# A change to a kernel

A Trainium2 kernel in Tile. Each change is traced through the code before it is run; then its result is given, and at the end why.

## The inputs

From the reference program:

~~~python
D_MODEL = 2048
BATCH = 1
SEQ = 512
DEPTH = 1
DEC_BATCH = 8
DEC_SEQ = 8
PAST_LEN = 2048
PAGE_SIZE = 128
N_HEADS = 16
HEAD_DIM = 64
KV_HEADS = 4
Q_PER_KV = N_HEADS // KV_HEADS
ATT_WIDTH = N_HEADS * HEAD_DIM
KV_WIDTH = KV_HEADS * HEAD_DIM
CMP_BLOCK = 32
SEL_BLOCK = 64
CMP_PER_SEL = SEL_BLOCK // CMP_BLOCK
N_SEL = 16
WINDOW = 512
Q_BLOCK = 128
SCALE = HEAD_DIM ** -0.5
D_RNN = 1024
RNN_BLOCKS = 16
RNN_BLOCK_DIM = D_RNN // RNN_BLOCKS
CONV_W = 4
LRU_C = 8.0
IN_SIZES = (ATT_WIDTH, 6 * KV_WIDTH, 3 * N_HEADS, ATT_WIDTH, D_RNN, D_RNN, D_MODEL, D_MODEL)
IN_COLS = 2 * ATT_WIDTH + 6 * KV_WIDTH + 3 * N_HEADS + 2 * D_RNN + 2 * D_MODEL
EPS = 1e-6
NEG = -1e30
TINY = 1e-30
kernel_name = 'nsa_rglru_gated_hybrid_step'
~~~

The reference program's inputs, by name, type and shape:

~~~text
x_prompt: float32 [1, 512, 2048]
x_sample: float32 [8, 8, 2048]
cache_cmp: float32 [1, 160, 128, 2, 4, 64]
cache_sel: float32 [1, 160, 128, 2, 4, 64]
cache_win: float32 [1, 8, 512, 2, 4, 64]
state_h: float32 [1, 8, 1024]
state_conv: float32 [1, 8, 3, 1024]
page_table: int32 [8, 16]
norm_g: float32 [1, 2048]
w_in: float32 [1, 2048, 9776]
q_norm_g: float32 [1, 64]
k_norm_g: float32 [1, 3, 64]
w_cmp: float32 [1, 32, 2, 64]
conv_w: float32 [1, 4, 1024]
conv_b: float32 [1, 1024]
w_rg: float32 [1, 16, 64, 64]
b_rg: float32 [1, 1024]
w_ig: float32 [1, 16, 64, 64]
b_ig: float32 [1, 1024]
lru_lambda: float32 [1, 1024]
w_att_out: float32 [1, 1024, 2048]
w_rnn_out: float32 [1, 1024, 2048]
w_out: float32 [1, 2048, 2048]
~~~

## The kernel

This version passes the check below. Parts that the changes do not touch are left out, as marked.

~~~python
from contextlib import ExitStack
import numpy as np
import concourse.bass as bass
import concourse.tile as tile
from concourse import mybir
from concourse.bass import ds
from concourse._compat import with_exitstack
F = mybir.dt.float32
R = mybir.dt.float32r
I32 = mybir.dt.int32
AF = mybir.ActivationFunctionType
OP = mybir.AluOpType
AX = mybir.AxisListType
VLAG = 4
KEPT = 3
NORM = 15
BASE = 2.0
SQS = 4
TURN = 5
WARM = 9
KEEP = 5, 3, 3, 2, 1
KB, KS, KO = 2, 2, 0
FULL = (0, 1)
CF, PG = 18, 25
YSTD = 4
SCH = 22, 38, 66, 5
D = 2048
SEQ = 512
DB = 8
DT = 8
NT = 576
HF = 288
KG = 4
HD = 64
RNN = 1024
NPAGE = 16
NPOOL = 160
NEG = -1e30
TINY = 1e-30
EPS = 1e-6
CST = {}
def _constants():
    cols, at = [], 0
    def add(name, a):
        nonlocal at
        a = np.asarray(a, np.float32).reshape(128, -1)
        CST[name] = (at, a.shape[1])
        cols.append(a)
        at += a.shape[1]
    p = np.arange(128)
    f = np.arange(128)
# ... lines 52 to 69 left out
CONST = _constants()
PAR = {}
for _n, _w in (("ng", 16), ("gq", 1), ("gk0", 1), ("gk12", 1), ("cw", 32), ("cb", 8), ("bga", 8), ("bgb", 8), ("lam", 8)):
    PAR[_n] = (sum(w for _, w in PAR.values()), _w)
NPAR = sum(w for _, w in PAR.values())
def column_tiles():
    off = dict(q=0, kv=1024, gn=2560, ga=2608, rx=3632, rg=4656, gma=5680, gmr=7728)
    def kv(br, s, g):
        return off["kv"] + ((br * 2 + s) * KG + g) * HD + np.arange(HD)
    tiles = [(("gn",), off["gn"] + np.arange(48))]
# ... lines 80 to 97 left out
def nsa_rglru_step(ctx, tc, a, o):
    nc = tc.nc
    T, V, A, G, S = nc.tensor, nc.vector, nc.scalar, nc.gpsimd, nc.sync
    PS = bass.MemoryType.PSUM
    ctx.enter_context(tc.manual_schedule())
    cp = ctx.enter_context(tc.tile_pool(name="cp", bufs=1))
    wp = ctx.enter_context(tc.tile_pool(name="wp", bufs=1))
    xp = ctx.enter_context(tc.tile_pool(name="xp", bufs=1))
    ep = ctx.enter_context(tc.tile_pool(name="ep", bufs=1))
    ps = ctx.enter_context(tc.tile_pool(name="ps", bufs=1, space=PS))
    dp = ctx.enter_context(tc.tile_pool(name="dp", bufs=1, space=bass.MemoryType.DRAM))
    banks = {"g": 2, "s": 2, "t": 2, "o": 1, "m": 1}
    current = {tag: [] for tag in banks}
    def bank(tag):
        t = ps.tile([128, 512], F, tag=tag, name=tag, bufs=banks[tag])
        current[tag] = (current[tag] + [t])[-banks[tag]:]
        return t
    def held_bank(tag, t):
        assert any(t is u for u in current[tag]), tag
        return t
    cqs = ExitStack()
    cq = cqs.enter_context(tc.tile_pool(name="cq", bufs=1))
    par = cp.tile([128, NPAR], F, name="par")
    cst = cq.tile([128, CONST.shape[1]], F, name="cst")
    wcs = cq.tile([128, 4, 32], F, name="wcs")
    wcp = cq.tile([128, 32], F, name="wcp")
    pt_sb = cq.tile([1, DB * NPAGE], I32, name="pt_sb")
    def C(name):
        at, n = CST[name]
        return cst[:, at:at + n]
    def P(name, i=0):
        return par[:, PAR[name][0] + i:PAR[name][0] + i + 1]
    ident = C("ident")
    tg_d = {(w, j): dp.tile([128, NT], F, name=f"tg_{w}_{j}") for w in range(2) for j in range(16)}
    sg_d = {j: dp.tile([128, NT], F, name=f"sg_{j}") for j in range(8)}
    ot_d = {g: dp.tile([128, 2, 512], F, name=f"ot_{g}") for g in range(KG)}
    kc_d = {b: dp.tile([128, 4, 64], F, name=f"kc_{b}") for b in range(KEPT, DB)}
    m_d = {k: dp.tile([128, NT], F, name=f"m_{k}") for k in range(16)}
    gs_d = dp.tile([48, 64], F, name="gs_d")
    tiles = []
# ... lines 138 to 141 left out
    AHEAD = 3
# ... lines 143 to 151 left out
    slots, wunits, unit_of = [], [], {}
# ... lines 153 to 174 left out
    WRAW, WHL = 2, 3
    raw, whl = {}, {}
    def w_load(k):
        if k >= len(wunits):
            return
        n, u, _ = wunits[k]
        if tiles[n][0][0] == "Y":
            return
        t = wp.tile([128, 8, 128], F, tag="raw", name="raw", bufs=WRAW)
        S.dma_start(t, tiles[n][2][u])
        raw[k] = t
    def w_high(k):
        n, u, _ = wunits[k]
        hi = wp.tile([128, 8, 128], R, tag="whi", name="whi", bufs=WHL)
        lo = wp.tile([128, 8, 128], R, tag="wlo", name="wlo", bufs=WHL)
        A.activation(hi, raw[k], AF.Copy)
        whl[n, u] = (hi, lo)
    def w_low(k):
        n, u, _ = wunits[k]
        hi, lo = whl[n, u]
        V.tensor_sub(lo, raw.pop(k), hi.bitcast(F))
    def w_split(k):
        w_high(k)
        w_low(k)
    def etile(name):
        return ep.tile([128, NT], F, tag="e", name=name, bufs=5)
# ... lines 201 to 204 left out
    ap = att.enter_context(tc.tile_pool(name="ap", bufs=1))
    st = ExitStack()
    stp = st.enter_context(tc.tile_pool(name="stp", bufs=1))
    xsum = stp.tile([128, NT], F, name="xsum")
    warm = stp.tile([128, 1], F, name="warm")
    busy = stp.tile([128, 512], R, name="busy")
# ... lines 211 to 214 left out
    def keep_busy(n):
        for i in range(n):
            T.matmul(idle, busy[:, :128], busy, start=True, stop=True)
    keep_busy(WARM)
    gn_raw, gnw = [], []
    for u in range(2):
        gn_raw.append(stp.tile([128, 8, 48], F, name=f"gnr{u}"))
        gnw.append(stp.tile([128, 8, 112], R, name=f"gnw{u}"))
        G.memset(gnw[u][:, :, 48:64].bitcast(F), 0.0)
    def gn_split(u):
        A.activation(gnw[u][:, :, :48], gn_raw[u], AF.Copy)
        V.tensor_sub(gnw[u][:, :, 64:], gn_raw[u], gnw[u][:, :, :48].bitcast(F))
    ones = stp.tile([128, 128], F, name="ones")
    G.memset(ones, 1.0)
    sqs = [stp.tile([128, NT], F, tag="sq", name="sq", bufs=3) for _ in range(3)]
    xs = {}
    for c in range(8):
        xs[c] = stp.tile([128, 2, NT], F, name="xs", tag="xs", bufs=8)
# ... lines 233 to 242 left out
    def square(c):
        for b in range(2):
            if c + b == 0:
                A.activation(xsum, xs[0][:, 0], AF.Square)
                continue
            sq = sqs[(2 * c + b) % 3]
            A.activation(sq, xs[c][:, b], AF.Square)
            V.tensor_add(xsum, xsum, sq)
    def x_scale(k):
        x = xs[k // 2][:, k % 2]
        V.scalar_tensor_tensor(x, x, P("ng", k), rstd, OP.mult, OP.mult)
    def x_turn(k):
        x = xs[k // 2][:, k % 2]
        xh[k] = xp.tile([128, NT], R, tag="xh", name="xh", bufs=16)
        xl[k] = xp.tile([128, NT], R, tag="xl", name="xl", bufs=16)
        A.activation(xh[k], x, AF.Copy)
        V.tensor_sub(xl[k], x, xh[k].bitcast(F))
    for c in range(8):
        for b in range(2):
            k = 2 * c + b
            x = xs[c][:, b]
            xh[k] = xp.tile([128, NT], R, tag="xh", name="xh", bufs=16)
            xl[k] = xp.tile([128, NT], R, tag="xl", name="xl", bufs=16)
            A.activation(xh[k], x, AF.Copy, scale=P("ng", k))
            V.scalar_tensor_tensor(xl[k], x, P("ng", k), xh[k].bitcast(F), OP.mult, OP.subtract)
            if k in (0, 7):
                gn_split(k // 7)
# ... lines 270 to 276 left out
    rstd = cp.tile([128, NT], F, name="rstd")
    e2 = cq.tile([128, NT], F, name="e2")
    e2t = cq.tile([128, 4], F, name="e2t")
    gq8 = cp.tile([128, 1], F, name="gq8")
    V.tensor_scalar_mul(gq8, P("gq"), 0.125)
    def x_mean(h):
        hs = slice(h * HF, h * HF + HF)
        b = bank("m")
        T.matmul(b[:, :HF], ones, xsum[:, hs], start=True, stop=True)
        V.tensor_scalar(rstd[:, hs], b[:, :HF], 1.0 / D, EPS, op0=OP.mult, op1=OP.add)
    def x_norm():
        V.tensor_scalar_mul(e2, rstd, EPS)
        b = bank("m")
        for i in range(4):
            T.matmul(b[:, 2 * i:2 * i + 2], xsum[:, i * 128:i * 128 + 128], ones[:, :2], start=True, stop=True)
        V.tensor_scalar(e2t, b[:, :8].rearrange("p (i two) -> p i two", two=2)[:, :, 0], EPS / D, EPS * EPS,
                        op0=OP.mult, op1=OP.add)
        A.activation(rstd, rstd, AF.Sqrt)
        for h in range(2):
            hs = slice(h * HF, h * HF + HF)
            at(NORM + h, lambda hs=hs: V.reciprocal(rstd[:, hs], rstd[:, hs]), True)
    pp = {"stack": ExitStack()}
    later, behind = {}, {}
    def at(slot, fn, last=False):
        (behind if last else later).setdefault(slot, []).append(fn)
    now = [0]
    gT = ap.tile([128, 4, 48], F, name="gT")
    gR = ap.tile([128, 3, DB], F, name="gR")
    zs = ap.tile([128, 2, 4, 64], F, name="zs")
    kn = ap.tile([128, 2, 2, 64], F, name="kn")
    vn = ap.tile([128, 2, 2, 64], F, name="vn")
    osm = cp.tile([128, 8, 64], F, name="osm")
    VB = 2
    K, Q, VV, KC, VC, RQ = {}, {}, {}, {}, {}, {}
    zk = {}
    def store(fn, delay=2):
        at(now[0] + delay, fn)
    held = {}
    def evac(kind, h, b):
        hs = slice(h * HF, h * HF + HF)
        z = b[:, :HF]
        name = kind[0]
# ... lines 319 to 328 left out
                def sigmoids():
                    V.tensor_mul(t[:48], t[:48], rstd[:48])
                    A.activation(t[:48], t[:48], AF.Tanh, scale=0.5)
                    V.tensor_scalar(t[:48], t[:48], 0.5, 0.5, op0=OP.mult, op1=OP.add)
                at(NORM + 2, sigmoids)
                def gates():
                    m = bank("m")
                    for i in range(4):
                        T.transpose(m[:, i * 48:i * 48 + 48], t[:48, i * 128:i * 128 + 128], ident[:48, :48])
                    V.tensor_copy(gT.rearrange("p i c -> p (i c)"), m[:, :192])
                at(NORM + 4, gates)
                def rows():
                    S.dma_start(gs_d, t[:48, 512:576])
                    for br in range(3):
                        S.dma_start(gR[:, br, :], gs_d[br * 16:br * 16 + 16, :].rearrange("g (t b) -> (g t) b", b=8))
                at(NORM + 4, rows)
        elif name in ("c", "v"):
# ... lines 346 to 359 left out
            if name == "v":
                def vt():
                    for br in range(2):
                        V.tensor_copy(vn[(g % 2) * 64:(g % 2) * 64 + 64, g // 2, br, :], t[br * 64:br * 64 + 64, 512:576])
                    m = bank("t")
                    for k in range(4):
                        T.transpose(m[:, k * 128:k * 128 + 128], t[:, k * 128:k * 128 + 128], ident)
                    v = ap.tile([128, 4, 2, 2, 64], R, tag="v", name="v", bufs=VB)
                    src = m.rearrange("p (k br d) -> p k br d", k=4, br=2)
                    A.activation(v[:, :, :, 0, :], src, AF.Copy)
                    V.tensor_sub(v[:, :, :, 1, :], src, v[:, :, :, 0, :].bitcast(F))
                    VV[g] = v
                at(now[0] + after, vt)
            else:
                def comp():
# ... lines 375 to 378 left out
                    def total():
                        cc = ap.tile([128, 16], F, tag="cc", name="cc", bufs=2)
                        V.tensor_reduce(cc, pr[:, :512].rearrange("p (n j) -> p n j", j=32), axis=AX.X, op=OP.add)
                        def square():
                            sq = ap.tile([128, 16], F, tag="sq16", name="sq16", bufs=2)
                            A.activation(sq, cc, AF.Square)
                            held["cc"] = (cc, sq)
                        at(now[0] + 1, square)
                    at(now[0] + 1, total)
                at(now[0] + after, comp)
        elif name == "k":
            g = kind[1]
            if h == 0:
                held["k"] = ap.tile([128, NT], F, tag="kt", name="kt", bufs=1)
                held["ksq"] = ap.tile([128, NT], F, tag="ksq", name="ksq", bufs=1)
# ... lines 394 to 396 left out
            def ms():
                m = bank("m")
                T.matmul(m[:, :HF], C("bones"), sq[:, hs], start=True, stop=True)
                if g == 0:
                    V.scalar_tensor_tensor(sq[:, hs], m[:, :HF], 1.0 / HD, e2[:, hs], OP.mult, OP.add)
                else:
                    V.tensor_scalar(sq[:, hs], m[:, :HF], 1.0 / HD, EPS, op0=OP.mult, op1=OP.add)
            at(now[0] + 2, ms)
        elif name == "q":
            g, rp = kind[1], kind[2]
            n0 = min(SEQ - h * HF, HF)
            if h == 0:
                for hl in range(2):
                    Q[g, rp * 2 + hl] = ap.tile([128, SEQ], R, tag="q", name="q", bufs=8)
                held["qsq"] = etile("qsq")
            sq = held["qsq"]
            ts = slice(h * HF, h * HF + n0)
            for hl in range(2):
                q = Q[g, rp * 2 + hl]
                me, other = slice(hl * 64, hl * 64 + 64), slice(64 - hl * 64, 128 - hl * 64)
                A.activation(q[me, ts], b[me, :n0], AF.Copy, scale=gq8[me])
                V.scalar_tensor_tensor(q[other, ts], b[me, :n0], gq8[me], q[me, ts].bitcast(F), OP.mult, OP.subtract)
            A.activation(sq[:, ts], b[:, :n0], AF.Square)
            if h == 1:
# ... lines 421 to 427 left out
                def msq():
                    if rp == 0:
                        held["rq"] = ap.tile([128, 4, 4], F, tag="rq", name="rq", bufs=2)
# ... lines 431 to 459 left out
        elif name == "rx":
            c = kind[1]
            if h == 0:
                xr = rp_["p"].tile([128, 608], F, tag="xr", name="xr", bufs=2)
# ... lines 464 to 487 left out
        elif name == "ua":
# ... lines 489 to 492 left out
            if h == 0:
                mh[j] = xp.tile([128, NT], R, tag="xh", name="mh", bufs=16)
                ml[j] = xp.tile([128, NT], R, tag="xl", name="ml", bufs=16)
# ... lines 496 to 505 left out
    def norms(g):
# ... lines 507 to 520 left out
        def small():
# ... lines 522 to 524 left out
            kc2 = pp["p"].tile([128, 32], R, tag="kc2", name="kc2", bufs=2)
            kc = pp["p"].tile([128, 16], F, tag="kc", name="kc", bufs=2)
            lo = slice(0, 64)
            V.scalar_tensor_tensor(kc[lo], cc[lo], P("gk0")[lo], sq[lo], OP.mult, OP.mult)
            for hl in range(2):
                d = slice(hl * 64, hl * 64 + 64)
                A.activation(kc2[d, 0:16], kc[lo], AF.Copy)
            for hl in range(2):
                d = slice(hl * 64, hl * 64 + 64)
                V.tensor_sub(kc2[d, 16:32], kc[lo], kc2[lo, 0:16].bitcast(F))
            KC[g] = kc2
        def root(h):
            hs = slice(h * HF, h * HF + HF)
            V.reciprocal(v[:, hs], v[:, hs])
            V.scalar_tensor_tensor(k[:, hs], k[:, hs], P("gk12"), v[:, hs], OP.mult, OP.mult)
            if h == 1:
                store(lambda: S.dma_start(o["kv"][2 * KG + g], k))
        def split(br):
            me = slice(br * 64, br * 64 + 64)
            V.tensor_copy(kn[(g % 2) * 64:(g % 2) * 64 + 64, g // 2, br, :], k[me, 512:576])
            kh = pp["a"].tile([128, SEQ], R, tag="k", name="kh", bufs=4)
            kl = pp["a"].tile([128, SEQ], R, tag="k", name="kl", bufs=4)
            other = slice(64 - br * 64, 128 - br * 64)
            A.activation(kh[me], k[me, :SEQ], AF.Copy)
            A.activation(kh[other], k[me, :SEQ], AF.Copy)
            V.tensor_sub(kl[me], k[me, :SEQ], kh[me].bitcast(F))
            V.tensor_sub(kl[other], k[me, :SEQ], kh[me].bitcast(F))
            K[g, br] = (kh, kl)
        for n, f in enumerate((small, lambda: root(0), lambda: root(1), lambda: split(0), lambda: split(1), lambda: ready.add(g))):
            if n in FULL:
# ... lines 555 to 557 left out
    VCB = []
    for i in range(2):
        vc = ap.tile([128, 2, 64], R, name=f"vc{i}")
        G.memset(vc.bitcast(F), 0.0)
        VCB.append(vc)
    pc = ap.tile([128, 4, 128], F, name="pc")
# ... lines 564 to 576 left out
    CE = {}
    def c_first(g):
# ... lines 579 to 583 left out
        e = pp["p"].tile([128, 4, 4, 16], F, tag="ce", name="ce", bufs=1)
        sm = pp["p"].tile([128, 2, 4, 4], F, tag="csm", name="csm", bufs=2)
# ... lines 586 to 597 left out
    def c_second(g):
        e, sm = CE[g]
        e3, m3 = e.rearrange("p i r n -> p (i r) n"), sm.rearrange("p k i r -> p k (i r)")
        vis = C("vis").rearrange("p (i n) -> p i n", i=4)
        for i in range(4):
            V.tensor_mul(e[:, i], e[:, i], vis[:, i, None, :].to_broadcast([128, 4, 16]))
        V.tensor_reduce(m3[:, 1], e3, axis=AX.X, op=OP.add)
        V.tensor_scalar_max(m3[:, 1], m3[:, 1], TINY)
        V.reciprocal(m3[:, 1], m3[:, 1])
        V.tensor_mul(sm[:, 1], sm[:, 1], gT[:, :, g * 4:g * 4 + 4])
    def p_scores(x, part):
        g, i, br = x.g, x.i, x.br
        qs = slice(i * 128, i * 128 + 128)
        n = (i + 1) * 128
        rq = RQ[g]
        if br == 0:
# ... lines 614 to 618 left out
            return
        kh, kl = K[g, br - 1]
        z = C("z")[:, 384 - i * 128:512]
        sm = pp["p"].tile([128, 4, 2], F, tag="sm", name="sm", bufs=8)
        r0 = part * 2
        for r in (r0, r0 + 1):
            s = bank("s")
            T.matmul(s[:, :n], Q[g, r][:, qs], kh[:, :n], start=True, stop=False)
            T.matmul(s[:, :n], Q[g, r][:, qs], kl[:, :n], start=False, stop=True)
            p = pp["a"].tile([128, 512], F, tag="p", name="p", bufs=6)
            x.P[r] = p
# ... lines 630 to 635 left out
        def scale():
            V.reciprocal(sm[:, 3], sm[:, 2])
            V.tensor_mul(sm[:, 3], sm[:, 3], gT[:, i, br * 16 + g * 4 + r0:br * 16 + g * 4 + r0 + 2])
            for r in (r0, r0 + 1):
                p = x.P[r]
                G.tensor_scalar(p[:, :n], p[:, :n], sm[:, 3, r - r0:r - r0 + 1], 1.0, op0=OP.mult, op1=OP.mult)
        scales.append(scale)
    def p_turn(x, kt):
        t = bank("t")
        for r in range(4):
            src = pc[:, r, :] if x.br == 0 else x.P[r][:, kt * 128:kt * 128 + 128]
            T.transpose(t[:, r * 128:r * 128 + 128], src, ident)
        pt = pp["a"].tile([128, 2, 512], R, tag="pt", name="pt", bufs=3)
        hi, lo = pt[:, 0], pt[:, 1]
        A.activation(hi, t, AF.Copy)
        V.tensor_sub(lo, t, hi.bitcast(F))
        x.T = getattr(x, "T", {})
        x.T[kt] = (hi, lo)
    obank, scales = {}, []
    def p_out(x, kt):
# ... lines 656 to 660 left out
        v = VC[g].rearrange("p h d -> p (h d)") if br == 0 else VV[g][:, kt, br - 1].rearrange("p h d -> p (h d)")
        T.matmul(ob, v, hi, start=br == 0, stop=False)
        T.matmul(ob, v, lo, start=False, stop=br == 2 and kt == i)
        if br == 2 and kt == i:
            tmp = etile("ot")[:64, :512]
            A.activation(tmp, ob[64:128, :], AF.Copy)
            res = pp["p"].tile([128, 2, 128], F, tag="ores", name="ores", bufs=2)
            for par_ in range(2):
                def pick(t):
                    return t.rearrange("p (rp par q) -> p rp par q", rp=2, par=2)[:, :, par_, :]
                V.tensor_add(res[par_ * 64:par_ * 64 + 64], pick(ob[0:64, :]), pick(tmp[:, :]))
            store(lambda: S.dma_start(ot_d[g][:, :, i * 128:i * 128 + 128], res), 1)
    def prompt_steps():
# ... lines 674 to 678 left out
        while ic < len(blocks) or pend:
            moved = False
            for f in scales:
                f()
# ... lines 683 to 697 left out
                    p_scores(x, part)
                    ia += 1
                    moved = True
                    if part == x.parts - 1:
                        done_at[k] = step
            step += 1
            yield moved
    def live(k, cur):
        if cur >= len(pgroups):
            return True
        if pgroups[k].br:
            return sum(len(pgroups[j].P) for j in range(cur, k + 1)) <= 4
        return cur > k - 3
    def q_sample():
        sq = ap.tile([128, NT], F, tag="ksq", name="qsq", bufs=1)[:, :512]
        z2 = zs.rearrange("p c r t -> p (c r t)")
        A.activation(sq, z2, AF.Square)
        def mean():
            m = bank("m")
            T.matmul(m, C("bones"), sq, start=True, stop=True)
            V.tensor_scalar(sq, m, 1.0 / HD, EPS, op0=OP.mult, op1=OP.add)
            A.activation(sq, sq, AF.Sqrt)
        def root(h):
            hs = slice(h * 256, h * 256 + 256)
            V.reciprocal(sq[:, hs], sq[:, hs])
            V.scalar_tensor_tensor(z2[:, hs], z2[:, hs], gq8, sq[:, hs], OP.mult, OP.mult)
        for n, f in enumerate((mean, lambda: root(0), lambda: root(1))):
            at(now[0] + 1 + n, f)
    def q_batch(x):
        x.q = pp["s"].tile([128, 192], F, tag="qb", name="qb", bufs=1)
        G.memset(x.q, 0.0)
        for c in range(2):
            for gl in range(2):
                me = slice(gl * 64, gl * 64 + 64)
                off = c * 128 + gl * 32
                V.tensor_copy(x.q[me, off:off + 32].rearrange("p (r t) -> p r t", t=8), zs[me, c, :, x.b:64:8])
        x.qh = pp["s"].tile([128, 192], R, tag="qh", name="qh", bufs=2)
        x.ql = pp["s"].tile([128, 192], R, tag="ql", name="ql", bufs=2)
        A.activation(x.qh, x.q, AF.Copy)
        V.tensor_sub(x.ql, x.q, x.qh.bitcast(F))
    class Batch:
        pass
    batches = [Batch() for _ in range(DB)]
    for b, x in enumerate(batches):
        x.b = b
        x.P, x.T, x.V, x.K, x.cr = {}, {}, {}, {}, {}
    ids = {}
    def page(b, n, use):
        if n == 0:
            _, ids[use] = nc.values_load_multi_w_load_instructions(
                pt_sb[0:1, b * NPAGE:(b + 1) * NPAGE], [mybir.EngineType.SP], min_val=0, max_val=NPOOL - 1,
                skip_runtime_bounds_check_because="the table holds pages of this pool")
        return ids[use][n]
    def c_load(x, n):
        t = pp["p"].tile([128, 4, 128], F, tag="cr", name="cr", bufs=3)
        S.dma_start(t, a["cmp"][ds(page(x.b, n, "c"), 1)].rearrange("o p c f -> p (o c) f"))
        x.cr[n] = t
    def c_weigh(x, n):
        v = x.cr[n].rearrange("p c (n j) -> p c n j", j=32)
        G.tensor_tensor(v, v, wcs[:, :, None, :].to_broadcast([128, 4, 4, 32]), op=OP.mult)
    def c_reduce(x, n):
        if n == 0:
            x.kvx = pp["a"].tile([128, 4, 80], F, tag="skvx", name="skvx", bufs=3)
        v = x.cr.pop(n).rearrange("p c (n j) -> p c n j", j=32)
        V.tensor_reduce(x.kvx[:, :, 8 + n * 4:12 + n * 4], v, axis=AX.X, op=OP.add)
        if n == 15 and x.b >= KEPT:
            S.dma_start(kc_d[x.b], x.kvx[:, :, 8:72])
    def c_fetch(x):
        if x.b >= KEPT:
            x.kvx = pp["a"].tile([128, 4, 80], F, tag="skvx", name="skvx", bufs=3)
            S.dma_start(x.kvx[:, :, 8:72], kc_d[x.b])
    def c_square(x):
        x.sq = pp["s"].tile([128, 2, 64], F, tag="ssq", name="ssq", bufs=2)
        A.activation(x.sq, x.kvx[:, 0:2, 8:72], AF.Square)
        for c, new in ((0, kn), (2, vn)):
            for br in range(2):
                G.tensor_copy(x.kvx[:, c:c + 2, br * 72:br * 72 + 8], new[:, :, br, x.b:64:8])
    def c_norm(x):
        sq = x.sq
        m = bank("m")
        T.matmul(m[:, :128], C("bones"), sq.rearrange("p c n -> p (c n)"), start=True, stop=True)
        x.m = m
    def c_root(x):
        sq, m = x.sq, held_bank("m", x.m)
        V.tensor_scalar(sq.rearrange("p c n -> p (c n)"), m[:, :128], 1.0 / HD, EPS, op0=OP.mult, op1=OP.add)
        A.activation(sq, sq, AF.Sqrt)
    def c_keys(x):
        V.reciprocal(x.sq, x.sq)
        V.scalar_tensor_tensor(x.kvx[:, 0:2, 8:72], x.kvx[:, 0:2, 8:72], P("gk0"), x.sq, OP.mult, OP.mult)
    def s_scores(dst, x, k):
        for c in range(2):
            T.matmul(dst, x.q[:, c * 64:c * 64 + 128], k(c), start=c == 0, stop=c == 1)
    def x_scores(x):
        m = bank("m")
        s_scores(m[:, :80], x, lambda c: x.kvx[:, c, :])
        x.m = m
    def x_exp(x):
        m = held_bank("m", x.m)
        x.e = pp["s"].tile([128, 80], F, tag="se", name="se", bufs=3)
        x.sm = pp["s"].tile([128, 24], F, tag="ssm", name="ssm", bufs=3)
        sm = x.sm
        V.tensor_add(x.e[:, 0:8], m[:, 0:8], C("snew"))
        V.tensor_add(x.e[:, 72:80], m[:, 72:80], C("snew"))
        V.tensor_reduce(sm[:, 0:1], m[:, 8:72], axis=AX.X, op=OP.max, negate=True)
        A.activation(x.e[:, 8:72], m[:, 8:72], AF.Exp, bias=sm[:, 0:1], accum_out=sm[:, 1:2])
    def x_prob(x):
        sm = x.sm
        V.tensor_scalar_max(sm[:, 1:2], sm[:, 1:2], TINY)
        V.reciprocal(sm[:, 1:2], sm[:, 1:2])
        V.tensor_scalar_mul(x.e[:, 8:72], x.e[:, 8:72], sm[:, 1:2])
    def x_sum(x):
        m = bank("m")
        T.matmul(m[:, :64], C("rsum"), x.e[:, 8:72], start=True, stop=True)
        x.m = m
    def x_select(x):
        m = held_bank("m", x.m)
        imp = pp["s"].tile([128, 32], F, tag="imp", name="imp", bufs=2)
        v8 = pp["s"].tile([128, 2, 8], F, tag="v8", name="v8", bufs=2)
        V.tensor_reduce(imp, m[:, :64].rearrange("p (n two) -> p n two", two=2), axis=AX.X, op=OP.add)
        V.memset(imp[:, 0:32:31], -2.0)
        V.max(v8[:, 0], imp)
        V.match_replace(imp, v8[:, 0], imp, -2.0)
        V.max(v8[:, 1], imp)
        V.memset(v8[:, 1, 5:8], -2.0)
        V.match_replace(imp, v8[:, 1], imp, -2.0)
        x.bias = pp["s"].tile([128, 32], F, tag="sbias", name="sbias", bufs=2)
        V.tensor_scalar(x.bias, imp, -1.5, NEG, op0=OP.is_gt, op1=OP.mult)
        V.tensor_scalar_mul(x.e[:, 8:72], x.e[:, 8:72], gR[:, 0, x.b:x.b + 1])
    kraw, vraw = {}, {}
    def k_load(x, n):
        t = ap.tile([128, 2, 256], F, tag="q", name="kr", bufs=8)
        if n < 8:
            for k in range(2):
                S.dma_start(t[:, :, k * 128:k * 128 + 128],
                            a["selk"][ds(page(x.b, 2 * n + k, "k"), 1)].rearrange("o p c f -> p (o c) f"))
        else:
            S.dma_start(t, a["wink"][x.b, :, :, (n - 8) * 256:(n - 8) * 256 + 256])
        kraw[x.b, n] = t
    def v_load(x, n):
        t = ap.tile([128, 2, 256], F, tag="q", name="vr", bufs=8)
        if n < 8:
            for k in range(2):
                S.dma_start(t[:, k], a["selv"][ds(page(x.b, 2 * n + k, "v"), 1)].rearrange("o p f -> p (o f)"))
        else:
            S.dma_start(t, a["winv"][x.b, :, (n - 8) * 2:(n - 8) * 2 + 2])
        vraw[x.b, n] = t
    def k_split(x, n):
        t = kraw.pop((x.b, n))
        kh = pp["s"].tile([128, 2, 256], R, tag="skh", name="skh", bufs=KB)
        kl = pp["s"].tile([128, 2, 256], R, tag="skl", name="skl", bufs=KB)
        A.activation(kh, t, AF.Copy)
        G.tensor_tensor(kl, t, kh.bitcast(F), op=OP.subtract)
        x.K[n] = kh, kl
    def k_scores(x, n):
        if n % 2 == 0:
            x.s = bank("s")
        kh, kl = x.K.pop(n)
        dst = x.s[:, n % 2 * 256:n % 2 * 256 + 256]
        for c in range(2):
            q = slice(c * 64, c * 64 + 128)
            T.matmul(dst, x.qh[:, q], kh[:, c, :], start=c == 0, stop=False)
            T.matmul(dst, x.ql[:, q], kh[:, c, :], start=False, stop=False)
            T.matmul(dst, x.qh[:, q], kl[:, c, :], start=False, stop=c == 1)
    def k_max(x, n2):
        s, sm = held_bank("s", x.s), x.sm
        p = pp["s"].tile([128, 512], F, tag="p2", name="sp", bufs=2) if (x.b * 5 + n2) % 8 > 5 else \
            pp["a"].tile([128, 512], F, tag="p", name="sp", bufs=6)
        x.P[n2] = p
        if n2 < 4:
            V.tensor_tensor_reduce(p.rearrange("p (n k) -> p n k", k=64), s.rearrange("p (n k) -> p n k", k=64),
                                   x.bias[:, n2 * 8:n2 * 8 + 8, None].to_broadcast([128, 8, 64]), 1.0, -3.0e38,
                                   OP.add, OP.max, sm[:, 4 + n2:5 + n2])
        else:
            V.tensor_tensor_reduce(p[:, :8], s[:, :8], C("wm"), 1.0, -3.0e38, OP.add, OP.max, sm[:, 9:10])
            V.tensor_tensor_reduce(p[:, 8:], s[:, 8:], C("zero").to_broadcast([128, 504]), 1.0, -3.0e38, OP.add, OP.max, sm[:, 11:12])
    def s_softmax(x):
        sm, e = x.sm, x.e
        V.tensor_reduce(sm[:, 8:9], e[:, 0:8], axis=AX.X, op=OP.max)
        V.tensor_reduce(sm[:, 10:11], e[:, 72:80], axis=AX.X, op=OP.max)
        V.tensor_reduce(sm[:, 2:3], sm[:, 4:9], axis=AX.X, op=OP.max, negate=True)
        V.tensor_reduce(sm[:, 3:4], sm[:, 9:12], axis=AX.X, op=OP.max, negate=True)
    def s_exp(x, n2):
        sm, e = x.sm, x.e
        if n2 < 5:
            p = x.P[n2]
            A.activation(p, p, AF.Exp, bias=sm[:, 3:4] if n2 == 4 else sm[:, 2:3],
                         accum_out=sm[:, 12 + n2:13 + n2] if n2 < 4 else sm[:, 17:18])
        else:
            A.activation(e[:, 0:8], e[:, 0:8], AF.Exp, bias=sm[:, 2:3], accum_out=sm[:, 16:17])
            A.activation(e[:, 72:80], e[:, 72:80], AF.Exp, bias=sm[:, 3:4], accum_out=sm[:, 18:19])
    def s_scale(x):
        sm, e = x.sm, x.e
        V.tensor_reduce(sm[:, 20:21], sm[:, 12:17], axis=AX.X, op=OP.add)
        V.tensor_reduce(sm[:, 21:22], sm[:, 17:19], axis=AX.X, op=OP.add)
        V.reciprocal(sm[:, 22:24], sm[:, 20:22])
        V.tensor_mul(sm[:, 22:24], sm[:, 22:24], gR[:, 1:3, x.b])
        V.tensor_scalar_mul(e[:, 0:8], e[:, 0:8], sm[:, 22:23])
        V.tensor_scalar_mul(e[:, 72:80], e[:, 72:80], sm[:, 23:24])
    def p_scale(x, n2):
        G.tensor_scalar(x.P[n2], x.P[n2], x.sm[:, 23:24] if n2 == 4 else x.sm[:, 22:23], 1.0, op0=OP.mult, op1=OP.mult)
    def s_turn(x, n2):
        t = x.t = bank("t")
        if n2 < 5:
            for k in range(4):
                T.transpose(t[:, k * 128:k * 128 + 128], x.P[n2][:, k * 128:k * 128 + 128], ident)
        else:
            T.transpose(t[:80, 0:128], x.e, ident)
            for c in range(2):
                T.transpose(t[:80, 128 + c * 128:256 + c * 128], x.kvx[:, 2 + c, :], ident)
    def s_turned(x, n2):
        t = held_bank("t", x.t)
        pt = pp["a"].tile([128, 4, 2, 2, 64], R, tag="pt", name="spt", bufs=3)
        x.T[n2] = pt
# ... lines 911 to 914 left out
        else:
# ... lines 916 to 918 left out
            v = ap.tile([128, 2, 2, 2, 128], R, tag="v", name="vx", bufs=VB)
# ... lines 920 to 923 left out
    def v_split(x, n):
        src = vraw.pop((x.b, n)).rearrange("p k (c d) -> p k c d", c=2)
        if n % 2:
            v = [pp["a"].tile([128, 1, 2, 2, 128], R, tag="k", name="sv1", bufs=4) for _ in range(2)]
            parts = [(v[u], src[:, u:u + 1]) for u in range(2)]
            x.V[n] = ([v[u][:, 0] for u in range(2)], parts)
        else:
            v = ap.tile([128, 2, 2, 2, 128], R, tag="v", name="sv", bufs=VB)
            parts = [(v, src)]
            x.V[n] = ([v[:, u] for u in range(2)], parts)
        for v, src in parts:
            A.activation(v[:, :, :, 0, :], src, AF.Copy)
    def v_low(x, n):
        for v, src in x.V[n][1]:
            V.tensor_sub(v[:, :, :, 1, :], src, v[:, :, :, 0, :].bitcast(F))
    def s_out(x, n):
# ... lines 940 to 943 left out
        v = x.V.pop(n)[0]
        rows = slice(0, 128) if n >= 0 else slice(0, 80)
        for u in range(2 if n >= 0 else 1):
            k = n % 2 * 2 + u if n >= 0 else 0
# ... lines 948 to 951 left out
    def s_sum(x):
        ob = held_bank("o", x.o)
        t1 = etile("t1")[:, :256].rearrange("p (c d) -> p c d", c=2)
        t2 = etile("t2")[:, :256].rearrange("p (c d) -> p c d", c=2)
        v = ob.rearrange("p (c h d) -> p c h d", c=2, h=2)
        A.activation(t1, v[:, :, 0, :], AF.Copy)
        V.tensor_add(t2, v[:, :, 1, :], t1)
        x.t2 = t2
    def s_fin(x):
        m = bank("m")
        for c in range(2):
            T.matmul(m[:, c * 64:c * 64 + 64], x.t2[:, c, :], C("ii"), start=True, stop=True)
        x.m = m
    def s_put(x):
        m = held_bank("m", x.m)
        for gl in range(2):
            for pr in range(2):
                src = m[gl * 64:gl * 64 + 64, :128].rearrange("p (c gg rp par t) -> p c gg rp par t", c=2, gg=2, rp=2, par=2)[:, :, gl, :, pr, :]
                dst = osm[pr * 64:pr * 64 + 64, :, x.b:64:8].rearrange("p (c gg rp) t -> p c gg rp t", c=2, gg=2)[:, :, gl]
                V.tensor_copy(dst, src)
    def compress():
        todo = [(x, n) for x in batches[KEPT:] + batches[:KEPT] for n in range(16)]
        for k in range(len(todo) + 4):
            if k < len(todo):
                c_load(*todo[k])
            if 0 <= k - 2 < len(todo):
                c_weigh(*todo[k - 2])
            if 0 <= k - 3 < len(todo):
                c_reduce(*todo[k - 3])
            yield True
    def sample_events():
        ev = []
        period, to_scores, to_values, ahead = SCH
        def put(t, order, f, *args):
            ev.append((t, order, len(ev), f, args))
        for x in batches:
# ... lines 988 to 993 left out
            for n in range(10):
                m = s + n * period / 10
                put(m - KS - ahead, 9, k_load, x, n)
                put(m - KS, KO, k_split, x, n)
                put(m + 1, 3, k_scores, x, n)
                if n % 2:
# ... lines 1000 to 1040 left out
    def load_bd(c):
        t = rp_["p"].tile([128, 2, 128], F, tag="bd", name="bd", bufs=2)
        S.dma_start(t, a["w_bd"][c])
        bd[c] = t
    def split_bd(c):
        t = bd[c]
        hi = rp_["p"].tile([128, 2, 128], R, tag="bdh", name="bdh", bufs=2)
        lo = rp_["p"].tile([128, 2, 128], R, tag="bdl", name="bdl", bufs=2)
        A.activation(hi, t, AF.Copy)
        V.tensor_sub(lo, t, hi.bitcast(F))
        bd[c] = (hi, lo)
    def rnn_begin():
        nonlocal scv, sth, hout, cvout, lc
        p = rp_["p"]
        scv = p.tile([128, 8, 8, 3], F, name="scv")
        sth = p.tile([128, 8, 8], F, name="sth")
        hout = p.tile([128, 8, 9], F, name="hout")
        cvout = p.tile([128, 8, 9, 3], F, name="cvout")
        lc = p.tile([128, 6, 8], F, name="lc")
# ... lines 1060 to 1065 left out
        V.tensor_tensor(y, lam, s, op=OP.max)
        A.activation(y, y, AF.Exp, scale=-1.0)
# ... lines 1068 to 1082 left out
    def rnn_chunk(c, xr):
        p = rp_["p"]
        def rt(name):
            return p.tile([128, NT], F, tag="rt", name=name, bufs=6)
# ... lines 1087 to 1095 left out
        def tap(k):
            w = P("cw", c * 4 + k)
            V.scalar_tensor_tensor(xc[:, :SEQ], xr[:, k:k + SEQ], w, xc[:, :SEQ], OP.mult, OP.add)
            V.scalar_tensor_tensor(xcs, xs_[:, :, k:k + 8], w, xcs, OP.mult, OP.add)
# ... lines 1100 to 1103 left out
        def split():
            split_bd(c)
            for w in range(2):
                me, other = slice(w * 64, w * 64 + 64), slice(64 - w * 64, 128 - w * 64)
                t = p.tile([128, NT], R, tag=f"xb{w}", name="xb", bufs=1)
                A.activation(t[me], xc[me], AF.Copy)
                V.tensor_sub(t[other], xc[me], t[me].bitcast(F))
                xb.append(t)
        def gate(w):
            me = slice(w * 64, w * 64 + 64)
            for h in range(2):
                hs = slice(h * HF, h * HF + HF)
                b = bank("s")
                for k in range(2):
                    T.matmul(b[:, :HF], bd[c][k][:, w, :], xb[w][:, hs], start=k == 0, stop=k == 1)
                for n, t in enumerate((tr, ti)):
                    z = slice(n * 64, n * 64 + 64)
                    A.activation(t[me, hs], b[z, :HF], AF.Tanh, scale=0.5, bias=lc[z, 2 + w, c:c + 1])
        def decay():
            A.activation(aa, tr, AF.Exp, scale=lc[:, 0, c:c + 1], bias=lc[:, 0, c:c + 1])
            A.activation(tr, tr, AF.Tanh, scale=lc[:, 1, c:c + 1], bias=lc[:, 1, c:c + 1])
            A.activation(tr, tr, AF.Sqrt, scale=0.25)
            V.scalar_tensor_tensor(ti, ti, 1.0, xc, OP.add, OP.mult)
            V.scalar_tensor_tensor(ti, aa, 1.0, ti, OP.add, OP.mult)
        def scan():
            V.tensor_mul(ti, ti, tr)
            u0, a0 = ti[:, SEQ::8], aa[:, SEQ::8]
            V.tensor_mul(xc[:, 0:8], a0, sth[:, c])
            V.tensor_add(u0, u0, xc[:, 0:8])
            V.memset(a0, 0.0)
            hh = p.tile([128, NT], F, tag="hh", name="hh", bufs=2)
            V.tensor_tensor_scan(hh, aa, ti, 0.0, OP.mult, OP.add)
            V.tensor_copy(hout[:, c, 0:1], hh[:, SEQ - 1:SEQ])
            V.tensor_copy(hout[:, c, 1:], hh[:, SEQ + 7::8])
            held["hh", c] = hh
# ... lines 1139 to 1143 left out
    def rnn_out(c, s):
        def gated():
            hh = held.pop(("hh", c))
            G.tensor_tensor(s[:, :SEQ], s[:, :SEQ], hh[:, :SEQ], op=OP.mult)
            ss = s[:, SEQ:].rearrange("p (t b) -> p t b", b=8)
            V.tensor_mul(ss, ss, hh[:, SEQ:].rearrange("p (b t) -> p t b", t=8))
        def split():
            hi = rp_["h"].tile([128, NT], R, tag="hr", name="hrh", bufs=16)
            lo = rp_["h"].tile([128, NT], R, tag="hr", name="hrl", bufs=16)
            A.activation(hi, s, AF.Copy)
            V.tensor_sub(lo, s, hi.bitcast(F))
            hr[c] = (hi, lo)
            if c == 7:
                S.dma_start(o["h"], hout)
                S.dma_start(o["cv"], cvout)
        at(now[0] + 2, gated)
        at(now[0] + 3, split)
    def oa_make(ct):
        t = rp_["p"].tile([128, NT], F, tag="oat", name="oat", bufs=3)
        s = rp_["p"].tile([128, NT], F, tag="oas", name="oas", bufs=3)
        S.dma_start(t[:, :SEQ], ot_d[ct // 2][:, ct % 2, :])
        S.dma_start(s, sg_d[ct])
        at(now[0] + 2, lambda: oa_split(ct, t, s))
    def oa_split(ct, t, s):
        G.tensor_tensor(t[:, :SEQ], t[:, :SEQ], s[:, :SEQ], op=OP.mult)
        G.tensor_tensor(t[:, SEQ:], osm[:, ct, :], s[:, SEQ:], op=OP.mult)
        at(now[0] + 1, lambda: oa_low(ct, t))
    def oa_low(ct, t):
        hi = rp_["p"].tile([128, NT], R, tag="oa", name="oah", bufs=16)
        lo = rp_["p"].tile([128, NT], R, tag="oa", name="oal", bufs=16)
        A.activation(hi, t, AF.Copy)
        V.tensor_sub(lo, t, hi.bitcast(F))
        oa[ct] = (hi, lo)
    t13, t42, yraw, ysum = {}, {}, {}, {}
    e12 = {}
    def y_fetch(i):
        e12[i] = etile("ye"), etile("yo")
        for e, k in zip(e12[i], (2 * i, 2 * i + 1)):
            S.dma_start(e, m_d[k])
    def y_factors(i):
        e, f = e12.pop(i)
        lo_, hi_ = slice(0, HF), slice(HF, NT)
        V.tensor_sub(e[:, lo_], e[:, hi_], e[:, lo_])
        V.tensor_sub(e[:, hi_], f[:, hi_], e[:, hi_])
        V.tensor_sub(f[:, hi_], f[:, hi_], e[:, lo_])
        V.tensor_sub(f[:, lo_], f[:, lo_], f[:, hi_])
        for t, pool, tag, to in ((e, "h", "hr", t13), (f, "p", "t42", t42)):
            hi = rp_[pool].tile([128, NT], R, tag=tag, name="th", bufs=16)
            lo = rp_[pool].tile([128, NT], R, tag=tag, name="tl", bufs=16)
# ... lines 1193 to 1195 left out
    def y_load(j, c, par_):
        tag, bufs = ("ya", 2) if c and par_ else ("yr", 3)
        t = rp_["p"].tile([128, 8, 128], F, tag=tag, name=tag, bufs=bufs)
        S.dma_start(t, a["w_out"][j + c, par_])
        yraw[j, c, par_] = t
    def y_sum(n, j, which):
        a11, a21 = yraw[j, 0, 0], yraw[j, 1, 0]
        if which == 1:
            t = ysum[1] = wp.tile([128, 8, 128], F, tag="raw", name="s1", bufs=WRAW)
            V.tensor_add(t, a21, yraw[j, 1, 1])
            units = {0: a11, 2: yraw[j, 0, 1], 5: t, 6: yraw[j, 1, 1]}
        elif which == 2:
            t = ysum[2] = wp.tile([128, 8, 128], F, tag="raw", name="s2", bufs=WRAW)
# ... lines 1209 to 1218 left out
    def y_plan(n, j):
        b = slot_of[n]
        at(b - 7, lambda: y_load(j, 0, 0))
        at(b - 6, lambda: (y_load(j, 0, 1), y_load(j, 1, 1)))
        at(b - 6, lambda: y_load(j, 1, 0), True)
        for which, s in ((1, b - 4), (2, b - 3), (3, b - 3), (4, b - 2)):
            at(s, lambda which=which: y_sum(n, j, which), True)
    ybank = {}
    YPROD = ((0, 0, "g", True), (1, 1, "s", True), (1, 0, "g", False), (3, 1, "h", True),
             (2, 1, "t", True), (3, 0, "s2", True), (2, 0, "h", False))
    def y_product(n, j, u):
        rows, half, tag, begins = YPROD[u]
        if begins:
            ybank[tag] = bank({"h": "g", "s2": "s"}.get(tag, tag))
        gb = ybank[tag]
        wh, wl = whl[n, u]
        for i in range(8):
            r_h, r_l = t42[i] if rows == 2 else t13[i] if rows == 3 else (mh[2 * i + rows], ml[2 * i + rows])
            T.matmul(gb[:, :HF], wh[:, i, :], r_h[:, HS[half]], start=begins and i == 0, stop=False, skip_group_check=True)
            T.matmul(gb[:, :HF], wh[:, i, :], r_l[:, HS[half]], start=False, stop=False, skip_group_check=True)
            T.matmul(gb[:, :HF], wl[:, i, :], r_h[:, HS[half]], start=False, stop=i == 7, skip_group_check=True)
        evs.append((("Y", j, u), 0, gb))
    def y_evac(j, u, z):
        r = res_in[j].rearrange("p c (h t) -> p (c h) t", h=2)
        to = {0: r[:, 1:], 1: r[:, 1:2], 2: r[:, 0:1], 3: r[:, 3:], 4: r[:, 1:], 5: r[:, 1::2], 6: r[:, 2:3]}[u]
        V.scalar_tensor_tensor(to, z[:, None, :].to_broadcast([128, to.shape[1], HF]), 0.25, to, OP.mult, OP.add)
        if u == 5:
            store(lambda: (S.dma_start(o["y"][j], r[:, :2]), S.dma_start(o["y"][j + 1][:, HF:], r[:, 3])), 1)
        elif u == 6:
            store(lambda: S.dma_start(o["y"][j + 1][:, :HF], r[:, 2]), 0 if j == 14 else 1)
    psteps, ssteps, pages = prompt_steps(), None, compress()
    prompt_done = False
    first_r = next(n for n, t in enumerate(tiles) if t[0][0] == "rx")
    first_u = next(n for n, t in enumerate(tiles) if t[0][0] == "ur")
# ... lines 1253 to 1263 left out
    HS = slice(0, HF), slice(HF, NT)
    def gn_products(c):
        for k in (2 * c, 2 * c + 1):
# ... lines 1267 to 1269 left out
            for h in range(2):
                if k == 0:
                    gbs["gn", h] = bank("s")
                T.matmul(gbs["gn", h][:112, :HF], w, xh[k][:, HS[h]], start=k == 0, stop=False, skip_group_check=True)
            for h in range(2):
                T.matmul(gbs["gn", h][:48, :HF], w[:, :48], xl[k][:, HS[h]], start=False, stop=k == 15, skip_group_check=True)
        if c == 7:
            for h in range(2):
                evs.append((tiles[0][0], h, gbs["gn", h]))
    def first_products(s):
# ... lines 1280 to 1283 left out
        for k in (2 * s, 2 * s + 1):
            wh, wl = whl[1, k // 8]
            for h in range(2):
                if k == 0:
                    gbs[h] = bank("g")
                T.matmul(gbs[h][:, :HF], wh[:, k % 8, :], xh[k][:, HS[h]], start=k == 0, stop=False)
                T.matmul(gbs[h][:, :HF], wl[:, k % 8, :], xh[k][:, HS[h]], start=False, stop=False)
                T.matmul(gbs[h][:, :HF], wh[:, k % 8, :], xl[k][:, HS[h]], start=False, stop=k == 15)
        if s == 7:
            for h in range(2):
# ... lines 1294 to 1300 left out
    def turn_products(q):
        for k in range(4 * q, 4 * q + 4):
            wh, wl = whl[TURN, k // 8]
            for h in range(2):
                if k == 0:
                    gbs[h] = bank("gs"[h])
                T.matmul(gbs[h][:, :HF], wh[:, k % 8, :], xh[k][:, HS[h]], start=k == 0, stop=False)
                T.matmul(gbs[h][:, :HF], wl[:, k % 8, :], xh[k][:, HS[h]], start=False, stop=False)
                T.matmul(gbs[h][:, :HF], wh[:, k % 8, :], xl[k][:, HS[h]], start=False, stop=k == 15)
        if q == 3:
            for h in range(2):
                evs.append((tiles[TURN][0], h, gbs[h]))
    def sample_work(s):
        nonlocal sample_n
        while sample_n is not None and sample_n < (s + 0.5 - sample_from) / (sample_to - sample_from):
            sample_n = next(ssteps, None)
# ... lines 1317 to 1320 left out
    for s, (n, h, u) in enumerate(slots):
        now[0] = s
        kind, m, units = tiles[n]
        if s == slot_of[first_r]:
# ... lines 1325 to 1333 left out
            rp_["h"] = ctx.enter_context(tc.tile_pool(name="hp", bufs=1))
            rp_["s"] = ExitStack()
            rp_["p"] = rp_["s"].enter_context(tc.tile_pool(name="rp", bufs=1))
            rnn_begin()
        if s == slot_of[first_u] - 9:
# ... lines 1339 to 1343 left out
            rp_["p"] = rp_["s"].enter_context(tc.tile_pool(name="up", bufs=1))
            for ct in range(8):
                at(s + 3 * ct // 2, lambda ct=ct: oa_make(ct))
        if s == slot_of[first_y]:
# ... lines 1348 to 1351 left out
            rp_["p"] = ctx.enter_context(tc.tile_pool(name="yp", bufs=1))
# ... lines 1353 to 1364 left out
        if s == slot_of[TURN] + 5:
            st.close()
            pp["a"] = att.enter_context(tc.tile_pool(name="lp", bufs=1))
            pp["p"] = pp["stack"].enter_context(tc.tile_pool(name="pp", bufs=1))
# ... lines 1369 to 1378 left out
        if s < slot_of[first_r]:
            if not prompt_done:
# ... lines 1381 to 1383 left out
                if prompt_done:
# ... lines 1385 to 1389 left out
                    pp["s"] = att.enter_context(tc.tile_pool(name="sp", bufs=1))
# ... lines 1391 to 1400 left out
        for n2 in range(n, len(tiles)):
# ... lines 1402 to 1404 left out
            if name in ("ua", "ur") and "p" in rp_ and s >= slot_of[first_u] - 9 and (name == "ur", j) not in gates_in:
                t = gates_in[name == "ur", j] = rp_["p"].tile([128, NT], F, tag="tgi", name="tgi", bufs=4)
                S.dma_start(t, tg_d[int(name == "ur"), j])
            if name in ("y", "Y") and j not in res_in and s >= slot_of[first_y]:
                j -= j % 2
                res_in[j] = res_in[j + 1] = rp_["p"].tile([128, 2, NT], F, tag="res", name="res", bufs=2)
# ... lines 1411 to 1427 left out
        for step, (h2, k) in enumerate([(h, k) for k in range(8)]):
# ... lines 1429 to 1432 left out
            gb = gbs[h2]
            hs = slice(h2 * HF, h2 * HF + HF)
            if step == 4 and ssteps is not None and s < slot_of[first_r]:
                sample_work(s + 1)
# ... lines 1437 to 1442 left out
            else:
                r_h, r_l = xh[kk], xl[kk]
            T.matmul(gb[:, :HF], wh[:, k, :], r_h[:, hs], start=kk == 0, stop=False)
            T.matmul(gb[:, :HF], wh[:, k, :], r_l[:, hs], start=False, stop=False)
            T.matmul(gb[:, :HF], wl[:, k, :], r_h[:, hs], start=False, stop=last and k == 7)
            if last and k == 7:
                evs.append((kind, h2, gb))
# ... lines 1450 to 1455 left out
_OUT = {
# ... lines 1457 to 1459 left out
def _layout(x):
# ... lines 1461 to 1464 left out
    tiles = column_tiles()
# ... lines 1466 to 1490 left out
    def ch(v):
        return v.reshape(8, 128).T
    bg = np.stack([f["b_rg"][0], f["b_ig"][0]]).reshape(2, 8, 2, 64).transpose(0, 3, 1, 2).reshape(128, 8, 2)
    gk = f["k_norm_g"][0]
    r["par"] = c(np.concatenate([
        f["norm_g"][0].reshape(16, 128).T, np.tile(f["q_norm_g"][0], 2)[:, None], np.tile(gk[0], 2)[:, None],
# ... lines 1497 to 1501 left out
    def both(t, shape_p, shape_s):
        return shape_p, shape_s
# ... lines 1504 to 1522 left out
def kernel(**inputs):
    import concourse.bacc as _bacc
    from concourse.bass_utils import run_bass_kernel_spmd as _run
    nc = _bacc.Bacc("TRN2", target_bir_lowering=False, num_devices=1, dynamic_dma_scratch_size=1024)
    arrays = {f"in_{k}": v for k, v in _layout(inputs).items()}
    a = {k[3:]: nc.dram_tensor(k, v.shape, mybir.dt.from_np(v.dtype), kind="ExternalInput").ap() for k, v in arrays.items()}
    o = {k: nc.dram_tensor(f"out_{k}", s, F, kind="ExternalOutput").ap() for k, s in _OUT.items()}
    with tile.TileContext(nc) as tc:
        nsa_rglru_step(tc, a, o)
    r = _run(nc, [arrays], core_ids=[0])
    return _results({k: r.results[0][f"out_{k}"] for k in _OUT})
~~~

## The check

Each version is built for the chip and then run in the instruction-level simulator with its race detector on. The run must end, and the outputs must be finite and agree with the reference within bounds. A version can fail by a data race, a semaphore race, a deadlock, NaN or inf, wrong values, a read of memory that it has not written, or a refusal by the build. The simulator fills memory that was never written with NaN and refuses most reads of bytes that still belong to an earlier tile. Tile gives a tile its slot at its first write; tiles of one tag take their slots in the order in which the code first writes them, while other ready work may be reordered; a deadlock over slots is found when the kernel is built.

## Change 1, to the kernel above

~~~diff
--- before.py
+++ after.py
@@ -843,10 +843,7 @@
         vraw[x.b, n] = t
     def k_split(x, n):
         t = kraw.pop((x.b, n))
-        kh = pp["s"].tile([128, 2, 256], R, tag="skh", name="skh", bufs=KB)
-        kl = pp["s"].tile([128, 2, 256], R, tag="skl", name="skl", bufs=KB)
-        A.activation(kh, t, AF.Copy)
-        G.tensor_tensor(kl, t, kh.bitcast(F), op=OP.subtract)
+        kh = kl = t
         x.K[n] = kh, kl
     def k_scores(x, n):
         if n % 2 == 0:
@@ -854,10 +851,7 @@
         kh, kl = x.K.pop(n)
         dst = x.s[:, n % 2 * 256:n % 2 * 256 + 256]
         for c in range(2):
-            q = slice(c * 64, c * 64 + 128)
-            T.matmul(dst, x.qh[:, q], kh[:, c, :], start=c == 0, stop=False)
-            T.matmul(dst, x.ql[:, q], kh[:, c, :], start=False, stop=False)
-            T.matmul(dst, x.qh[:, q], kl[:, c, :], start=False, stop=c == 1)
+            T.matmul(dst[c * 64:c * 64 + 64], x.q[:, c * 128:c * 128 + 64], kh[:, c, :], start=True, stop=True)
     def k_max(x, n2):
         s, sm = held_bank("s", x.s), x.sm
         p = pp["s"].tile([128, 512], F, tag="p2", name="sp", bufs=2) if (x.b * 5 + n2) % 8 > 5 else \
~~~

### Trace

1. The diff, hunk by hunk.
 - `k_split`: drops the `skh`/`skl` tiles, the ScalarE copy and the GpSimd subtract. `x.K[n]` now holds the raw tile `t` twice (tag `q`, `bufs=8`, float32 [128, 2, 256]).
 - `k_scores`: three matmuls per `c` over 128 output rows become one per `c` over 64 rows, `dst[c * 64:c * 64 + 64]`. Its weights are `x.q[:, c * 128:c * 128 + 64]` (tag `qb`, `bufs=1`) in place of `x.qh`/`x.ql` (`bufs=2`).

2. Values: do the new columns carry the same product? `q_batch` writes `off = c * 128 + gl * 32`, so data sits in columns 0..63 and 128..191, with zeros in 64..127. The old `c=0` slice 0..127 gave rows 0..63 data and rows 64..127 zero; `c=1`, slice 64..191, gave the reverse. Their sum is exactly what the new code writes: rows 0..63 from columns 0..63, rows 64..127 from 128..191. Full float32 products are no less precise than the split.

3. Operand legality: `x.q` and `t` are both float32, as in `x_scores`, which multiplies `x.q` by float32 `x.kvx`. Output is 64 x 256 float32, 1 KiB of a 2 KiB bank, starting at partition 0 or 64. The Trainium skill's TensorE page allows column tile positions 0/32/64/96, so 64 is legal.

4. Accumulation bits: each matmul has `start=True, stop=True`. For odd `n` this clears bits over the bank in the written quadrants, including the even half's columns. The PSUM page says only bits are cleared, not data, and the even half is already finished. `k_max` reads intact sums.

5. Longer life of `t`: do eight `q` slots suffice? `SCH = 22, 38, 66, 5`, `KS = 2`. Load is at `m - 7`, old last read at `m - 2`, new last read at `m + 1`. Steps are 2.2 apart. If V loads alternate with K loads, eight allocations back is the K tile four earlier, read at `m - 8.8 + 1 = m - 7.8`, ahead of the load at `m - 7`. The V events lie in left-out `sample_events` lines; the printed numbers leave this slot count workable, by 0.8.

6. Longer life of `x.q`: `qb` has one slot. Before the change its readers were the two split lines in `q_batch` and `x_scores`, through `s_scores`. Now `k_scores` reads it for n = 0 at `s + 1`, n = 5 at `s + 12`, n = 9 at `s + 20.8`. Batches are 22 apart if `period` spaces them, so batch b+1's n = 0 scores follow at `s + 23`.

7. When does batch b+1 first write `qb`? `G.memset(x.q, 0.0)` in `q_batch` takes the slot, and it can only do so after batch b's n = 9 scores. The exact event time is left out. What must follow it is printed: `x_scores`, `x_exp`, `x_prob`, `x_sum`, `x_select`, which produces `x.bias`, read by `k_max` n2 = 0 after scores n = 1 at about `s + 25.2`. To avoid overlap, `q_batch` would have to fall after `s + 20.8`, squeezing copies, splits, two dependent PE stages and the top-16 chain into about four steps.

8. Does the passing code suggest overlap? `qh` and `ql` were given two slots while the scratch `qb` had one. That matches `q_batch(b+1)` being issued while batch b's scores still need their query, with `qb` itself dead after the early `x_scores`.

9. What follows from overlap: under `manual_schedule` the engines take the written order. Pool's memset for b+1 waits for PE's `k_scores(b, 9)`. PE meets `x_scores(b+1)`, which needs that `x.q`, before `k_scores(b, 9)` if the selection chain starts in the middle of the scores. PE waits on Pool and VectorE, and Pool waits on a later PE instruction: a closed cycle over the slot.

10. Could it be a race instead? Tile tracks the new reads of `t` and `x.q` as ordinary accessors, so release waits on them; stale bytes are not read. Space falls, as two tags disappear. The removed ScalarE and GpSimd work has no hand-written waits attached.

11. Forecast: arithmetic, bank use and operand forms close. The single-slot `qb`, now held through ten score steps while the next batch's query must be built for its selection, is the fault expected first: a slot cycle found at build. The left-out event times are the remaining doubt.

Verdict before the run: it deadlocks (chance of passing: 25 in 100).

### Result

The version deadlocked.

~~~text
DeadlockException: Deadlock detected!
Tile qb_9061 (needed by I-9062, InstMemset from kernel.py::728) is waiting for a slot of tag 'qb' (without tag= or offset=, a tile's tag is its name) of pool 'sp' (bufs=1); all of that tag's slots are held by qb_8804.
Tile raw_9125 (needed by I-9126, InstDMACopy from kernel.py::184) is waiting for a slot of tag 'raw' (without tag= or offset=, a tile's tag is its name) of pool 'wp' (bufs=2); all of that tag's slots are held by raw_8931, raw_9028.
If the tiles on a line above must be live at the same time, raise bufs= for their tag or give some of them another tag.
  line 1524, in kernel: with tile.TileContext(nc) as tc:
~~~

## Trying a fix

Steps 6 to 9 found it: `qb_9061` is the next batch's `x.q`, first written by `I-9062`, the `G.memset`, while `qb_8804` holds the only slot until the new reads in `k_scores`. `raw_9125` is another wait in the same stall. `qb` needs the two slots of `qh`.

~~~diff
--- before.py
+++ after.py
@@ -725,5 +725,5 @@
             at(now[0] + 1 + n, f)
     def q_batch(x):
-        x.q = pp["s"].tile([128, 192], F, tag="qb", name="qb", bufs=1)
+        x.q = pp["s"].tile([128, 192], F, tag="qb", name="qb", bufs=2)
         G.memset(x.q, 0.0)
         for c in range(2):
~~~

`x.q` now lives until `k_scores` for n = 9, as `x.qh` did with two slots, so two should serve. The added 768 bytes per partition fit in the 8192 freed by `skh` and `skl`. The remaining risk is tag `q`: raw key tiles live about eight steps instead of five, beside value tiles whose times are left out. That could hide a second stall, but the count looks workable. Chance of passing: 82 in 100.

The patched version passed the check.

The run confirms that two `qb` slots remove the deadlock; the patched version was not run on a chip. The patch cures the fault and keeps both hunks of the change. It gives up 768 bytes per partition, and the `qh` and `ql` tiles are still written, though no matmul reads them now; dropping those lines is a further clean-up.

## Why change 1 failed

The message shows the wait: while every slot of a tag is held, the first write of its next tile waits. Tile releases a slot only after the last access to the tile in it. Before the change the score loop read `x.qh` and `x.ql`, two slots each, and the single slot of `x.q` was needed only up to `x_scores`. What carries the wait from the memset back to the scores that would release the slot is likely `x_scores`, or VectorE copies behind the memset; the message does not name it.

On a chip. The build stops while the instructions are being ordered, so no program exists and nothing reaches a chip.

The trace in hindsight. The forecast was right, by the true cause. Steps 6, 7 and 9 decided it. Steps 7 and 9 rest on the event time of `q_batch`, which is left out, and step 8 infers it from slot counts; the message confirms the held slot, though not the PE route of step 9. Step 5 guesses the V loads. The message names no tag `q` tile, and the patched version, which keeps the same loads and reads of that tag, passed with its eight slots; the margin of 0.8 itself was not measured. The `raw` wait was not foreseen, and it is gone with two `qb` slots.

To carry over. When an edit replaces split copies by the tile they were made from, find the last read that the source tile inherits and compare its `bufs` with that of the copies: here one `qb` slot took over reads that two `qh` slots had served.
